# A change to a kernel

A Trainium2 kernel in raw Bass. Each change is traced through the code before it is run; then its result is given, and at the end why.

## The inputs

From the reference program:

~~~python
D_MODEL = 1024
BATCH = 1
SEQ = 512
DEPTH = 1
HGRN_KDIM = 128
HGRN_VDIM = 128
HGRN_HEADS = D_MODEL // HGRN_KDIM
HGRN_WIDTH = HGRN_HEADS * HGRN_KDIM
GLA_CHUNK = 64
SG_CHUNK = 128
SG_GROUP_CH = 128
SG_GROUPS = D_MODEL // SG_GROUP_CH
SG_WIDTH = SG_GROUPS * SG_GROUP_CH
IN_SPLITS = (HGRN_WIDTH, HGRN_WIDTH, HGRN_WIDTH, HGRN_WIDTH, HGRN_WIDTH,
             SG_WIDTH, SG_WIDTH, SG_WIDTH, D_MODEL, D_MODEL)
IN_WIDTH = 5 * HGRN_WIDTH + 3 * SG_WIDTH + 2 * D_MODEL
RMS_EPS = 1e-6
LN_EPS = 1e-5
LB_FLOOR = 1e-20
DEPTH_2 = 2
GRID_W = 64
CTX_LEN = 256
N_MIXERS = 2
BLK = 128
WINDOW = 128
ROPE_BASE = 10000.0
EPS = 1e-6
NEG_INF = -1e30
A_HEADS = 16
A_KV_HEADS = 4
A_GROUP = A_HEADS // A_KV_HEADS
A_HEAD_DIM = 64
A_WIDTH = A_HEADS * A_HEAD_DIM
A_KV_WIDTH = A_KV_HEADS * A_HEAD_DIM
A_IN = A_WIDTH + 2 * A_KV_WIDTH + A_WIDTH
B_HEADS = 16
B_NOPE = 64
B_ROPE = 32
B_V = 64
B_Q_RANK = 256
B_KV_RANK = 128
B_WIDTH = B_HEADS * B_V
_drawn_inputs = setup_inputs
def setup_inputs(seed=0):
    out = dict(first_inputs(seed))
    for name, value in second_inputs(seed + 1).items():
        if name != "x":
            out[name + "_2"] = value
    return out
def setup_inputs(seed=0):
    import zlib
    import numpy as np
    out = dict(_drawn_inputs(seed))
    spreads = {}
    factors = {'gnorm_w': 3.68,
     'ln_w': 5.623,
     'ln_b': 8.0,
     'b_s': 3.073,
     'norm_g_0_2': 8.0,
     'ada_b_0_2': 3.962,
     'a_sinks_0_2': 8.0,
     'norm_g_1_2': 8.0,
     'ada_b_1_2': 5.299,
     'b_q_norm_1_2': 8.0,
     'b_kv_norm_1_2': 8.0}
    for name, (base, spread) in spreads.items():
        noise = np.random.default_rng([zlib.crc32(name.encode()), seed]).standard_normal(out[name].shape)
        drawn = base * np.exp(spread * noise) if base else spread * noise
        out[name] = __import__('jax').numpy.asarray(drawn.astype(out[name].dtype))
    for name, factor in factors.items():
        out[name] = (out[name] * factor).astype(out[name].dtype)
    return out
~~~

## The kernel

This version passes the check below. Parts that the changes do not touch are left out, as marked.

~~~python
import concourse.bass as bass
from concourse import mybir
from contextlib import ExitStack
F32 = mybir.dt.float32
F32R = mybir.dt.float32r
U8 = mybir.dt.uint8
ACT = mybir.ActivationFunctionType
ALU = mybir.AluOpType
AX = mybir.AxisListType
P = 128
D = 1024
KT = D // P
# ... lines 13 to 16 left out
PAIRS = HEADS // 2
GCH = 8
STRIP = 256
RMS_EPS = 1e-6
LN_EPS = 1e-5
# ... lines 22 to 30 stand in the diff
B_QK = B_NOPE + B_ROPE
ALL = C + S
NC = C // P
BLK = 128
NEG_INF = -1e30
EPS = 1e-6
class Phase:
    def __init__(self, before, iters, strips, counted=True):
        self.iters, self.strips = iters, strips
        self.split = [i for i, s in enumerate(strips) if s != "ada"]
        self.n0 = before.n0 + before.iters * len(before.strips) if before else 0
        self.k0 = before.k0 + before.iters * len(before.split) if before else 0
        self.a0 = before.a0 + before.iters * (len(before.strips) - len(before.split)) if before else 0
        self.per = 2 * len(self.split) if counted else 0
        self.t0 = before.t0 + before.iters * before.per if before else 0
# ... lines 46 to 51 left out
    def t(self, it, s):
        return self.per * it + (self.t0 + 2 * sum(i < s for i in self.split) * (self.per > 0))
    def w(self, s):
        return sum(i < s for i in self.split) % 2
    def j(self, s):
        return sum(i < s and i not in self.split for i in range(len(self.strips)))
    def a(self, it, s):
        m = len(self.strips) - len(self.split)
        return m * it + (self.a0 + sum(i < s and i not in self.split for i in range(len(self.strips))))
def block_kernel(nc, t):
    ctx = ExitStack()
    with ctx:
# ... lines 64 to 74 left out
        raw = at("raw", [P, 2, 2048], F32, r_raw)
# ... lines 76 to 93 left out
        ws_sum = at("ws_sum", [P, GCH, P], F32, r_yb + 12 * KB)
# ... lines 95 to 165 left out
        k_b = [at(f"k_b{n}", [P, ALL], F32, b) for n, b in enumerate(
            [r_h + 24 * KB, r_h + 27 * KB, r_ya + 28 * KB, r_ya + 14 * KB])]
        turn_b = [at(f"turn_b{n}", [P, ALL], F32, r_ya + 14 * KB + 3 * KB * n) for n in range(2)]
        prob_b = [at(f"prob_b{n}", [P, ALL], F32, b) for n, b in enumerate(
# ... lines 170 to 172 left out
        r_bc_b = [at(f"r_bc_b{n}", [P, 2, 2, B_V], F32, b) for n, b in enumerate([r_ya + 23 * KB, r_ya + 31 * KB])]
# ... lines 174 to 222 left out
        ada = at("ada", [P, 96], F32, region(384))
        c_sig = at("c_sig", [P, 2, KT], F32, region(64))
        r_gms = region(64)
        g_ms = at("g_ms", [P, 2, 2 * NT], F32, r_gms)
        x0_st = at("x0_st", [P, 3, NT], F32, r_gms)
        c_raw = cols("c_2").tensor[:, ROW["c_2"][0]:ROW["c_2"][0] + 16].rearrange("p (o k) -> p o k", o=2)
# ... lines 229 to 235 stand in the diff
        ln_rows = at("ln_rows", [P, P], F32, r_tmp + 512)
        ln_cols = at("ln_cols", [P, 2 * GCH], F32, r_mv + 64)
        sink8 = at("sink8", [P, A_HEADS], F32, region(64))
        mods = at("mods", [P, 2, KT], F32, region(64))
        ps = ctx.enter_context(nc.psum_tensor("ps", [P, 8, S], F32))
# ... lines 241 to 251 left out
        s_free = sem("s_free")
# ... lines 253 to 257 left out
        s_setup = sem("s_setup")
# ... lines 259 to 290 left out
        s_wsum = sem("s_wsum")
# ... lines 292 to 393 left out
        w_in = t["w_in"][0, :, :].rearrange("(k p) n -> p k n", p=P)
        IN = {n: i * D for i, n in enumerate(
            ("q", "ff", "fb", "i", "ga", "u", "v", "gb", "ma", "mb"))}
        ada0 = t["ada_w_0_2"].rearrange("(k p) n -> p k n", p=P)
        ada1 = t["ada_w_1_2"].rearrange("(k p) n -> p k n", p=P)
# ... lines 399 to 401 left out
        heads = Phase(None, PAIRS, HEAD_STRIPS)
        gates = Phase(heads, GCH // 2, GATE_STRIPS)
        merge = Phase(gates, KT // 2, MERGE_STRIPS)
        outs = Phase(merge, KT // 4, OUT_STRIPS)
# ... lines 406 to 422 left out
        def key_parts(k, i):
            n, lo = P * len(quad_blocks(i)), max(i - 1, NC) * P
            if i < NC or lo == C:
                parts = [(c, k[:, c:min(c + S, n)]) for c in range(0, n, S)]
            else:
                both = bass.AP(tensor=k[:, :].tensor, offset=k[:, :].offset, ap=[k[:, :].ap[0], [lo, 2], [1, C]])
                parts = [(0, both)] + ([(S, k[:, lo + C:lo + n - C])] if n > S else [])
            return parts
        def k_of(a, slot, n=STRIP):
            return a[:, slot, 0:KT * n].rearrange("p (k n) -> p k n", k=KT)
        @block.sync
        def _(sp):
            sp.dma_start(ident[:, :], t["ident"]).then_inc(s_const, 16)
            for n in range(NT):
                sp.dma_start(x_tok[:, n, :], t["x"][0, n * P:(n + 1) * P, :]).then_inc(s_x[n], 16)
            sp.dma_start(k_of(raw, 0), w_in[:, :, IN[HEAD_STRIPS[0]]:IN[HEAD_STRIPS[0]] + STRIP]).then_inc(s_raw[0], 32)
            def load(ph, it, s, src):
                n = ph.n(it, s)
                if s >= 2 or ph.last or not (isinstance(it, int) and it == 0):
                    kinds = (tuple(ph.strips[s - 2:s]) if s >= 2 else
                             tuple(ph.strips[-2:] if not (isinstance(it, int) and it == 0) else ph.last)[s:] + tuple(ph.strips[:s]))
                    splits = sum(k != "ada" for k in kinds)
                    if kinds[0] == "ada":
                        sp.wait_ge(s_ada, ph.a(it, s) - (2 - splits) + 1)
                    else:
                        sp.wait_ge(s_lo, ph.k(it, s) - splits + 1)
                for dst, part in src:
# ... lines 450 to 459 stand in the diff
            heads_it(0, 1)
# ... lines 461 to 477 stand in the diff
                    if kind == "ada":
                        src = ada1[:, :, bass.ds(ca + (4 + merge.j(s)) * STRIP, STRIP)]
                    elif kind in ("ma", "mb"):
                        src = w_in[:, :, bass.ds(c + IN[kind], STRIP)]
                    else:
                        src = (wpa if kind == "pa" else wpb)[:, :, bass.ds(c, STRIP)]
                    load(merge, it, s, [(k_of(raw, s % 2), src)])
            merge_it(0)
            sp.wait_ge(s_yb, GCH)
            sp.wait_ge(s_mix, GCH)
            sp.dma_start(x_again[:, :, :], t["x"][0, :, :].rearrange("(n p) d -> p n d", p=P)).then_inc(s_x2, 16)
            for it in range(1, merge.iters):
                merge_it(it)
            for it in range(outs.iters):
                for s in range(2):
                    load(outs, it, s, [(k_of(raw, s % 2), w_out[:, :, (2 * it + s) * STRIP:(2 * it + s + 1) * STRIP])])
            sp.wait_ge(s_mh, KT)
            sp.wait_ge(s_ml, KT)
            sp.dma_start(c_tok[:, :, :], t["ctx_2"][0, :, :].rearrange("(n p) d -> p n d", p=P)).then_inc(s_in2, 16)
            sp.wait_ge(s_xt, 2 * KT)
            sp.dma_start(cos_a[:, :], t["cos_a"]).then_inc(s_taba, 16)
            sp.dma_start(sin_a[:, :], t["sin_a"]).then_inc(s_taba, 16)
            sp.dma_start(sink8[:, :], t["a_sinks_0_2"].partition_broadcast(P)).then_inc(s_taba, 16)
            def cols_of(w, c, n=STRIP):
                return w.rearrange("(k p) n -> p k n", p=P)[:, :, c:c + n]
            def plain(ph, w, c0):
                for it in range(ph.iters):
                    for s in range(2):
                        load(ph, it, s, [(k_of(raw, s % 2), cols_of(w, c0 + (2 * it + s) * STRIP))])
# ... lines 507 to 509 left out
            sp.wait_ge(s_free, a_g.t0)
            sp.dma_start(mask_a[:, :], t["mask_a"]).then_inc(s_mska, 16)
            def out_strip(n):
                load(a_out, n // 2, n % 2, [(k_of(raw, n % 2), cols_of(t["a_w_o_0_2"], n * STRIP))])
            out_strip(0)
            for g in range(1, A_KV):
                if g == 2:
                    sp.wait_ge(s_asc, 4 * (NC + NT))
                    out_strip(1)
                    out_strip(2)
                for half in range(2):
                    low, up_ = slice(half * A_HD, (half + 1) * A_HD), slice((1 - half) * A_HD, (2 - half) * A_HD)
                    sp.wait_ge(s_aql, 2 * (g - 1) + half + 1)
                    dst = q_sk[g][:, :, :].rearrange("p (m h) s -> p m h s", h=2)[up_, :, half, :]
                    sp.dma_start(dst.bitcast(F32), q_all[low, 2 * g:2 * g + 2, :]).then_inc(s_aqd, 16)
            sp.wait_ge(s_apv, FIRST[A_QUADS])
            sp.dma_start(cos_b[0:B_QK, :], t["cos_b"]).then_inc(s_tabb, 16)
            sp.dma_start(sin_b[0:B_QK, :], t["sin_b"]).then_inc(s_tabb, 16)
            for n in range(4):
                sp.dma_start(cos_b[B_QK + 8 * n:B_QK + 8 * n + 8, :],
                             t["sin_b"][B_NOPE + 8 * (n ^ 1):B_NOPE + 8 * (n ^ 1) + 8, :]).then_inc(s_tabb, 16)
            out_strip(3)
            load(b_in, 0, 0, [(k_of(raw, 0), cols_of(t["b_w_in_1_2"], 0))])
            load(b_in, 0, 1, [(k_of(raw, 1, B_KVR + B_ROPE), cols_of(t["b_w_in_1_2"], B_QR, B_KVR + B_ROPE))])
            plain(b_g, t["b_w_in_1_2"], B_QR + B_KVR + B_ROPE)
            for s in range(2):
                load(b_v, 0, s, [(raw[:, s, 0:D], t["b_w_ukv_1_2"][:, s * D:(s + 1) * D])])
            uq = t["b_w_uq_1_2"].rearrange("(k p) n -> p k n", p=P)
            for m in range(B_HEADS // 2):
                if m >= 2:
                    sp.wait_ge(s_lo, b_up.k0 + m - 1)
                src = uq[:, :, 2 * m * B_QK:(2 * m + 2) * B_QK].rearrange("p k (h c) -> p k h c", h=2)
                dst = raw[:, m % 2, UP:UP + 4 * P].rearrange("p (k h c) -> p k h c", k=2, h=2)
                for h in range(2):
                    sp.dma_start(dst[:, :, h, 0:B_QK], src[:, :, h, :]).then_inc(s_rup[m % 2], 16)
                    sp.dma_start(dst[:, :, h, B_QK:P], src[:, :, h, B_NOPE:B_QK]).then_inc(s_rup[m % 2], 16)
                sp.dma_start(raw[:, m % 2, UP + 4 * P:UP + 6 * P], t["b_w_ukv_1_2"][:, 2 * m * P:(2 * m + 2) * P]).then_inc(s_rup[m % 2], 16)
            plain(b_out, t["b_w_o_1_2"], 0)
            for n in range(NT):
                for h in range(2):
                    sp.wait_ge(s_fe[h], n + 1)
                    sp.dma_start(t["out"][0, n * P:(n + 1) * P, h * S:(h + 1) * S], out_tok[:, n, h * S:(h + 1) * S]).then_inc(s_out, 16)
            sp.wait_ge(s_out, 32 * NT)
        @block.scalar
        def _(act):
            def hi(ph, it, s, used=None, c=slice(0, 2 * D)):
                act.wait_ge(s_raw[s % 2], 16 * ph.n(it, s) + 32 - 16 * (s % 2))
                done = ph.t(it, s) - 2
                if used:
                    act.wait_ge(*used)
                elif not (isinstance(done, int) and done <= 0):
                    act.wait_ge(s_proj, done)
                nc.scalar.activation(w_hi[:, ph.w(s), c], raw[:, s % 2, c], ACT.Copy).then_inc(s_hi, 1)
# ... lines 563 to 567 left out
            for n, name in enumerate(("ln_w", "ln_b")):
                act.dma_start(ln_rows[n * GCH:(n + 1) * GCH, :], t[name].rearrange("a b -> (a b)").rearrange("(k p) -> k p", p=P)).then_inc(s_const, 16)
            act.wait_ge(s_ones, 1)
            nc.scalar.activation(x0_st[:, 2, :], ones[:, 0:NT], ACT.Sqrt).then_inc(s_warm, 1)
            def hi_half(n):
                c = slice(n * D, (n + 1) * D)
                nc.scalar.activation(w_hi[:, 0, c], raw[:, 0, c], ACT.Copy).then_inc((s_hi0, s_hi)[n], 1)
# ... lines 575 to 582 left out
            for n in range(2, NT):
                nc.scalar.activation(x_tok[:, n, :], x_tok[:, n, :], ACT.Copy, scale=x0_st[:, 2, n:n + 1]).then_inc(s_xsa, 1)
# ... lines 585 to 588 left out
            for k in range(KT):
                act.wait_ge(s_xt, k + 1)
                nc.scalar.activation(h_hi[:, k, :], ps[:, k, :], ACT.Copy, scale=cols("norm_w")[:, k:k + 1]).then_inc(s_hh, 1)
            def set_up():
                act.wait_ge(s_wst, 1)
                nc.scalar.activation(wsT[:, :, :].rearrange("p g s -> p (g s)"), ps[:, 4:6, :].rearrange("p a s -> p (a s)"), ACT.Copy).then_inc(s_wst, 1)
                nc.scalar.activation(c_sig[:, :, :], c_raw, ACT.Sigmoid).then_inc(s_setup, 1)
                act.wait_ge(s_lbx, 1)
                nc.scalar.activation(lb_exp[:, :, :], lb_raw[:, :, :], ACT.Exp).then_inc(s_lbx, 1)
            def ada_part(ph, it, s, bank):
                act.wait_ge(s_ada, ph.a(it, s) + 1)
                nc.scalar.activation(ada_mid(ph, it, s)[:, :], ps[:, bank, 0:STRIP], ACT.Copy).then_inc(s_adasb, 1)
            def ada_out(ph, it, s, bank):
                act.wait_ge(s_adasum, ph.a(it, s) + 1)
                nc.scalar.activation(ada[:, bass.ds(4 * ph.a(it, s), 4)], ps[:, bank, STRIP:STRIP + 4],
                                     ACT.Copy).then_inc(s_adaev, 1)
            def head_tiles(it, first):
# ... lines 606 to 616 stand in the diff
                        hi(heads, it, heads.split[x + 1])
                    else:
                        hi(heads, it + 1, 0)
                    for j in range(2):
                        tt = 2 * x + j
                        if not first:
                            gla_act(it - 1, tt)
                        act.wait_ge(s_proj, heads.t(it, s) + j + 1)
                        bank, a, b = ps[:, j, :], tmp[:, 2 * j, :], tmp[:, 2 * j + 1, :]
                        if kind != "i" and not (first and s == 0):
                            act.wait_ge(s_free, heads.t(it, s) + j - 1)
                        if kind == "v":
                            nc.scalar.activation(a, bank, ACT.Square).then_inc(s_sig, 1)
                            if not first:
                                gla_keys(it - 1, tt)
                            act.wait_ge(s_pre, 2 * it + j + 1)
                            nc.scalar.activation(a, b, ACT.Sigmoid).then_inc(s_sig, 1)
                        elif kind in ("ff", "fb"):
                            nc.scalar.activation(a, bank, ACT.Sigmoid)
                            nc.scalar.activation(b, bank, ACT.Sigmoid, scale=-1.0).then_inc(s_sig, 1)
                        elif kind in ("q", "ga"):
# ... lines 638 to 645 stand in the diff
                d, x = [flat(a).rearrange("p (n a b) -> p n a b", a=2, b=b)[:, :, side, :] for a in (dst, src)]
                return nc.scalar.activation(d, x, ACT.Copy)
            def gla_keys(g, tt):
                if tt > 5:
                    return
# ... lines 651 to 656 left out
            def gla_act(g, tt):
                if tt == 0:
                    act.wait_ge(s_ks, g + 1)
                    act.wait_ge(s_y, g + 1)
                    nc.scalar.activation(kb[:, :, :], kb_new[:, :, :], ACT.Copy).then_inc(s_kcopy, 1)
                    nc.scalar.activation(kf[:, :, :], kf_new[:, :, :], ACT.Copy)
# ... lines 663 to 665 left out
                    nc.scalar.activation(a_diag[:, :, :, :].rearrange("p h n s -> p (h n s)"),
                                         ps[:, 2:4, :].rearrange("p a s -> p (a s)"), ACT.Copy).then_inc(s_gcp_act, 1)
                if tt == 7:
                    act.wait_ge(s_gla, 13 * g + 9)
                    nc.scalar.activation(a_128[:, :, :, :].rearrange("p h n s -> p (h n s)"),
                                         ps[:, 2:4, :].rearrange("p a s -> p (a s)"), ACT.Copy).then_inc(s_gcp_act, 1)
                if tt == 8:
                    act.wait_ge(s_gla, 13 * g + 10)
                    nc.scalar.activation(a_256[:, :, :, :].rearrange("p h n s -> p (h n s)"),
                                         ps[:, 2:6, :].rearrange("p a s -> p (a s)"), ACT.Copy).then_inc(s_gcp_act, 1)
# ... lines 676 to 678 left out
                if tt == 10:
# ... lines 680 to 682 left out
                    nc.scalar.activation(qb[:, :, :].rearrange("p h (n c) -> p (h n) c", c=P),
                                         g_ms[:, 0, :].unsqueeze(2).to_broadcast([P, 2 * NT, P]), ACT.Copy).then_inc(s_grs, 1)
            head_tiles(0, True)
            for it in range(1, PAIRS):
                head_tiles(it, False)
            def split_y(g):
                act.wait_ge(s_yb, g + 1)
# ... lines 690 to 696 stand in the diff
                        gla_act(g_last, tt)
# ... lines 698 to 708 stand in the diff
                            nc.scalar.activation(ya_hi[:, k, :], y_a[:, k, :], ACT.Copy).then_inc(s_yah, 1)
                    act.wait_ge(s_proj, gates.t(it, s) + j + 1)
                    if j == 0:
# ... lines 712 to 747 stand in the diff
            act.wait_ge(s_proj, outs.t0)
            for k in range(KT):
                act.wait_ge(s_m, k // 2 + 1)
                nc.scalar.activation(h_hi[:, k, :], merged[:, k, :], ACT.Copy).then_inc(s_mh, 1)
            act.wait_ge(s_yal, KT)
            for k in range(KT):
                act.wait_ge(s_xt, KT + k + 1)
                nc.scalar.activation(xT[:, k, :], ps[:, 2 + k % 4, :], ACT.Copy).then_inc(s_xe, 1)
                if k == 1:
                    hi(outs, 0, 1)
            hi(outs, 1, 0)
            for k in range(KT):
                act.wait_ge(s_ct, k + 1)
                nc.scalar.activation(xcT[:, k, :], ps[:, 6 + k % 2, 0:C], ACT.Copy).then_inc(s_ctx, 1)
# ... lines 762 to 767 left out
            def mod_hi(i, k, n, high, layer, o):
                shift = ada[:, 48 * layer + 2 * k + o:48 * layer + 2 * k + o + 1]
                src, scale = tmp[:, 2 + i % 2, 0:n], mods[:, o, k:k + 1]
                act.wait_ge(s_mt, i + 1)
                if k % 3:
                    if i >= 2:
                        act.wait_ge(s_mlo, i - 1)
                    nc.scalar.activation(ps[:, 6 + i % 2, 0:n], src, ACT.Identity, scale=scale, bias=shift)
                nc.scalar.activation(high, src, ACT.Identity, scale=scale, bias=shift).then_inc(s_mhi, 1)
# ... lines 777 to 790 left out
            hi(outs, 1, 1)
# ... lines 792 to 795 left out
            hi(a_q, 0, 0)
# ... lines 797 to 799 left out
            hi(a_q, 0, 1)
# ... lines 801 to 804 left out
            def order(phases):
                return [(ph, it, s) for ph in phases for it in range(ph.iters) for s in range(len(ph.split))]
# ... lines 807 to 814 left out
            def a_stage(g, piece):
                if piece == 0:
                    if g >= 2:
                        act.wait_ge(s_asc, 4 * (NC + NT) * (g - 1))
                    nc.scalar.activation(kh_sk[g][:, :], k_all[:, g, :], ACT.Copy).then_inc(s_akh, 1)
                else:
# ... lines 821 to 823 left out
                    nc.scalar.activation(heads_of[r, :, half, :], q_all[r, 2 * g:2 * g + 2, :], ACT.Copy).then_inc(s_aqh, 1)
# ... lines 825 to 851 left out
            def a_even(c):
# ... lines 853 to 855 left out
                nc.scalar.activation(pT[c % 4][:, :], ps[:, 4, :], ACT.Copy).then_inc(s_aph, 1)
            def a_split(g):
                act.wait_ge(s_akl, A_KV)
                act.wait_ge(s_aout, (NC + NT) * (g + 1))
                for k in (2 * g, 2 * g + 1):
                    nc.scalar.activation(a_hi(k), q_all[:, k, :], ACT.Copy).then_inc(s_agh, 1)
# ... lines 862 to 913 left out
            for j in range(2):
                act.wait_ge(s_mt, 4 * KT + j + 1)
                nc.scalar.activation(cq_hi[:, j, :], ps[:, 6 + j, :], ACT.Copy).then_inc(s_mhi, 1)
# ... lines 917 to 920 left out
            for n, (ph, it, s) in enumerate(seq):
# ... lines 922 to 927 left out
                if n == 0:
                    act.wait_ge(s_mt, 4 * KT + 3)
                    nc.scalar.activation(ckv_hi[:, :], ps[:, 6:8, :].rearrange("p a s -> p (a s)")[:, 0:ALL], ACT.Copy).then_inc(s_mhi, 1)
            hi(b_v, 0, 1, (s_proj, b_v.t0), slice(0, UP))
            def up_hi(m):
# ... lines 933 to 936 left out
                nc.scalar.activation(w_hi[:, m % 2, c], raw[:, m % 2, c], ACT.Copy).then_inc(s_hi, 1)
# ... lines 938 to 942 left out
            def b_copy(c):
# ... lines 944 to 946 left out
                nc.scalar.activation(pT_b[c % 4][:, :], ps[:, 4 + c % 2, :], ACT.Copy).then_inc(s_bcp, 1)
            def b_split(j):
                act.wait_ge(s_bout, 2 * j + 2)
                nc.scalar.activation(b_hi[:, j, :], g_lat[:, j, :], ACT.Copy).then_inc(s_boh, 1)
            up_hi(0)
            for nv in range(1, 2 * B_KEYS, 2):
                act.wait_ge(s_vp, nv + 1)
                nc.scalar.activation(vb[:, nv % B_KEYS, nv // B_KEYS * S:(nv // B_KEYS + 1) * S], ps[:, 1, :],
                                     ACT.Copy).then_inc(s_vba, 1)
                if nv == 1:
                    up_hi(1)
            for x in range(B_QUADS + 1):
# ... lines 959 to 970 left out
                if x >= B_QUADS - 3 and x < B_QUADS - 1:
                    n = x - (B_QUADS - 3)
                    hi(b_out, 0, n, (s_up, 6 * (7 + n)))
            b_split(KT - 1)
            nc.scalar.activation(f_inv[:, 0, :], ones[:, 0:NT], ACT.Sqrt)
            for k in range(KT):
                if k in (2, 4):
                    hi(b_out, 1, k // 2 - 1)
                if k == NT + 1:
                    act.wait_ge(s_ft, 1)
                    for n in range(NT):
                        nc.scalar.activation(out_tok[:, n, 0:S], ps[:, 2 + n, :], ACT.Copy).then_inc(s_fcp, 1)
# ... lines 983 to 990 left out
            for n in range(NT):
                half = out_tok[:, n, 0:S]
                nc.scalar.activation(half, half, ACT.Copy, scale=f_inv[:, 2, n:n + 1]).then_inc(s_fe[0], 1)
        @block.gpsimd
        def _(pool):
            def lo(ph, it, s, c=slice(0, 2 * D)):
                pool.wait_ge(s_hi, ph.k(it, s) + 1)
                for a in range(c.start, c.stop, S):
                    p = slice(a, min(a + S, c.stop))
                    last = nc.gpsimd.tensor_tensor(w_lo[:, ph.w(s), p], raw[:, s % 2, p], w_hi[:, ph.w(s), p].bitcast(F32),
                                                   ALU.subtract)
                last.then_inc(s_lo, 1)
            nc.gpsimd.memset(cT[:, :], 0.0).then_inc(s_czero, 1)
            nc.gpsimd.memset(ones[:, :], 1.0).then_inc(s_ones, 1)
            for n in range(2):
                c = slice(n * D, (n + 1) * D)
                pool.wait_ge((s_hi0, s_hi)[n], 1)
                nc.gpsimd.tensor_tensor(w_lo[:, 0, c], raw[:, 0, c], w_hi[:, 0, c].bitcast(F32),
                                        ALU.subtract).then_inc((s_lo0, s_lo)[n], 1)
            for s in heads.split[1:]:
                lo(heads, 0, s)
            for it in range(1, PAIRS):
                for s in heads.split:
                    lo(heads, it, s)
            lo(gates, 0, 0)
            lo(gates, 0, 2)
            def split_y(g):
                pool.wait_ge(s_ybh, g + 1)
                nc.gpsimd.tensor_tensor(yb_lo[:, g, :], tmp[:, 3, :], yb_hi[:, g, :].bitcast(F32), ALU.subtract).then_inc(s_ybl, 1)
            for g in range(GCH):
                if g:
                    split_y(g - 1)
                if 1 <= g < GCH - 1:
                    lo(gates, (g + 1) // 2, 2 * ((g + 1) % 2))
                elif g:
                    lo(merge, 0, 0)
                if g >= 6:
                    for k in range(4 * (g - 6), 4 * (g - 6) + 4):
                        pool.wait_ge(s_yah, k + 1)
                        nc.gpsimd.tensor_tensor(ya_lo[:, k, :], y_a[:, k, :], ya_hi[:, k, :].bitcast(F32), ALU.subtract).then_inc(s_yal, 1)
            split_y(GCH - 1)
            for it in range(0, merge.iters):
                for s in merge.split[1:]:
                    lo(merge, it, s)
                lo(merge, it + 1, 0)
# ... lines 1036 to 1038 left out
            for n in range(1, 4):
                lo(outs, n // 2, n % 2)
            def strips(*phases):
                for ph in phases:
                    for it in range(ph.iters):
                        for s in range(2):
                            lo(ph, it, s)
            strips(a_q)
            strips(a_kv, a_g)
            lo(a_out, 0, 0)
# ... lines 1049 to 1084 left out
            for x in range(A_QUADS):
# ... lines 1086 to 1089 left out
                if g + 1 < A_KV:
                    if i == 0:
                        k_low(g + 1)
                    elif i <= 2:
                        q_low(g + 1, i - 1)
                elif 1 <= i <= 3:
                    a_split(i - 1)
            a_split(A_KV - 1)
            for n in range(1, 4):
                lo(a_out, n // 2, n % 2)
            lo(b_in, 0, 0)
            lo(b_in, 0, 1)
            lo(b_g, 0, 0)
            lo(b_g, 0, 1)
            for n in range(2, 4):
                lo(b_g, n // 2, n % 2)
# ... lines 1106 to 1133 left out
        def _(dve):
# ... lines 1135 to 1149 left out
            v.tensor_copy(ln_cols[:, :], ps[:, 7, P:P + 2 * GCH]).then_inc(s_vec, 1)
# ... lines 1151 to 1155 left out
            def set_up():
# ... lines 1157 to 1166 left out
                dve.wait_ge(s_setup, 1)
                dve.wait_ge(s_czero, 1)
                v.tensor_tensor(cT[:, 0:2 * KT].rearrange("p (k o) -> p o k", o=2), c_raw, c_sig[:, :, :],
                                ALU.mult).then_inc(s_setup, 1)
                pairs = ident[:, :].rearrange("p (q r) -> p r q", r=32)[:, 0:2, :]
                v.tensor_reduce(pick2[:, :], pairs, AX.X, ALU.add).then_inc(s_setup, 1)
# ... lines 1173 to 1177 left out
            def gla_double(g, l):
# ... lines 1179 to 1183 left out
                else:
                    src = tot_a if l % 2 == 0 else tot_b
# ... lines 1186 to 1223 left out
            def head_tiles(it, first):
                g = it - 1
                sig = 12 * it
                for x, s in enumerate(heads.split):
                    kind = HEAD_STRIPS[s]
                    for j in range(2):
# ... lines 1230 to 1250 left out
                        elif kind == "ga":
                            sig += 1
                            dve.wait_ge(s_sig, sig)
                            v.tensor_tensor(y_a[:, bass.ds(2 * it + j, 1), :], bank, a, ALU.mult).then_inc(s_free, 1)
                        elif kind == "v":
# ... lines 1256 to 1262 left out
                            v.tensor_tensor(vs[:, 2 * j:2 * j + 2, bass.ds(it * STRIP, STRIP)],
                                            bank.rearrange("p (n c) -> p n c", c=STRIP),
                                            a.rearrange("p (n c) -> p n c", c=STRIP), ALU.mult).then_inc(s_free, 1)
                            dve.wait_ge(s_free, heads.t(it, s) + j + 1)
                            for n in range(2 * j, 2 * j + 2):
                                v.bn_stats(v_bn[:, n, bass.ds(6 * it, 6)], vs[:, n, bass.ds(it * STRIP, STRIP)])
                        elif kind == "i":
                            dve.wait_ge(s_proj, heads.t(it, s) + j + 1)
                            v.tensor_copy(v_tok[:, 2 * j:2 * j + 2, :],
                                          bank.rearrange("p (n c) -> p n c", c=STRIP)).then_inc(s_free, 1)
# ... lines 1273 to 1281 left out
                    if kind == "fb":
                        dve.wait_ge(s_free, heads.t(it, s) + 2)
# ... lines 1284 to 1302 left out
            def combine(g):
# ... lines 1304 to 1309 left out
                dve.wait_ge(s_free, gates.t0 + 2 * g + 2)
# ... lines 1311 to 1322 left out
            def offsets():
                dve.wait_ge(s_lnp, 16)
                dve.wait_ge(s_wsum, 2)
                for g in range(GCH):
                    last = v.scalar_tensor_tensor(bs_all[:, g, :], ws_sum[:, g, :], ln_cols[:, GCH + g:GCH + g + 1], bs_all[:, g, :],
                                                  ALU.mult, ALU.add)
                link(last)
            dve.wait_ge(s_free, gates.t0)
            for g in range(GCH):
# ... lines 1332 to 1354 left out
            combine(GCH - 1)
            base_m = chain["n"]
            def merge_dve(it):
                for x, s in enumerate(merge.split):
                    for j in range(2):
                        col = bass.ds(2 * it + j, 1)
                        if x in (0, 2):
                            dve.wait_ge(s_sigm, 4 * it + x + j + 1)
                            dve.wait_ge(s_free, merge.t(it, s) + j)
                            dve.sem_inc(s_free, 1)
                        elif x == 1:
                            dve.wait_ge(s_proj, merge.t(it, s) + j + 1)
                            v.tensor_tensor(merged[:, col, :], ps[:, j, :], tmp[:, j, :], ALU.mult).then_inc(s_free, 1)
                        else:
                            dve.wait_ge(s_proj, merge.t(it, s) + j + 1)
# ... lines 1370 to 1376 stand in the diff
            chain["n"] = base_m + 2 * merge.iters
            def residual(tiles):
                for k in tiles:
                    dve.wait_ge(s_xe, k + 1)
                    dve.wait_ge(s_proj, outs.t0 + k + 1)
# ... lines 1382 to 1384 left out
            def modulation(layer, g):
                a = ada[:, 48 * layer:48 * layer + 48].rearrange("p (m k o) -> p m k o", m=3, o=2)
# ... lines 1387 to 1472 left out
            for it in range(a_q.iters):
                for s in range(2):
                    for j in range(2):
# ... lines 1476 to 1478 left out
                        src = ps[:, 4, j * C:(j + 1) * C] if m in (2, 3) else ps[:, 2 * j + 1, 0:C]
                        v.tensor_copy(q_all[:, m, 0:C], src).then_inc(s_free, 1)
# ... lines 1481 to 1490 left out
            for j in range(2):
                dve.wait_ge(s_proj, a_kv.t(0, 1) + j + 1)
                dst = va[:, NC:NC + NT, :] if j == 0 else va[:, 0:NC, :]
                src = ps[:, 2 * j:2 * j + (2, 1)[j], :].rearrange("p a s -> p (a s)").rearrange("p (n c) -> p n c", c=STRIP)
                v.tensor_copy(dst, src).then_inc(s_free, 1)
# ... lines 1496 to 1512 left out
            def a_max(x, h):
# ... lines 1514 to 1519 left out
                src = ps[:, 2 * (u % 2):2 * (u % 2) + 2, :].rearrange("p a s -> p (a s)")[:, 0:n]
# ... lines 1521 to 1669 left out
            def b_max(x, u):
# ... lines 1671 to 1674 left out
                src = ps[:, 2 * (n % 2):2 * (n % 2) + 2, :].rearrange("p a s -> p (a s)")[:, 0:ALL]
# ... lines 1676 to 1719 left out
        def _(pe):
# ... lines 1721 to 1751 left out
            def weight_sums():
                pe.wait_ge(s_wst, 2)
                for a in range(2):
                    last = mm(ps[:, 4 + a, :], ones[:, :], wsT[:, 4 * a:4 * a + 4, :].rearrange("p g s -> p (g s)"), start=True, stop=True)
                last.then_inc(s_wsum, 1)
# ... lines 1757 to 1779 left out
            def ada_strip(ph, it, s, bank):
                a = ph.a(it, s)
                pe.wait_ge(s_raw[s % 2], 16 * ph.n(it, s) + 32 - 16 * (s % 2))
                if not (isinstance(a, int) and a < 1):
                    pe.wait_ge(s_adaev, a)
                w = k_of(raw, s % 2)
                for k in range(KT):
                    q = k % 4 * 32
                    last = mm(ps[q:q + 32, bank, 0:STRIP], cT[:, 2 * k:2 * k + 32], w[:, k, :], start=(k < 4), stop=(k >= 4))
                last.then_inc(s_ada, 1)
            def ada_sum(ph, it, s, bank):
                pe.wait_ge(s_adasb, ph.a(it, s) + 1)
                for m in range(2):
                    last = mm(ps[:, bank, STRIP + 2 * m:STRIP + 2 * m + 2], ada_mid(ph, it, s)[:, m * P:(m + 1) * P], pick2[:, :],
                              start=True, stop=True)
                last.then_inc(s_adasum, 1)
            def gla(g, step):
# ... lines 1797 to 1803 left out
                elif step <= 7:
# ... lines 1805 to 1809 left out
                    elif step > 2:
                        pe.wait_ge(s_gcp_dve, 9 * g + step - 2)
                    k = kb_new if step == 1 else k_two
                    for h in range(2):
                        for n in range(NT):
                            tk = slice(n * P, (n + 1) * P)
                            q = q_two[:, h, tk]
                            q = bass.AP(tensor=q.tensor, offset=q.offset, ap=[q.ap[0], [2 * b, P // (2 * b)], [2 * S + b, 2], [1, b]])
                            o = ps[:, 2 + 2 * (step % 2) + h, tk].rearrange("p (m a b) -> p m a b", a=2, b=b)
                            last = mm(o, k[:, h, tk], q, start=True, stop=True)
                elif step == 8:
# ... lines 1821 to 1828 left out
                elif step == 9:
# ... lines 1830 to 1837 left out
                elif step == 10:
                    pe.wait_ge(s_gcp_act, 3 * g + 3)
                    for h in range(2):
                        for n in range(NT):
# ... lines 1842 to 1845 left out
                            for i, (m, a) in enumerate(att):
                                last = mm(out, v_tok[:, m, h * P:(h + 1) * P], a, start=(i == 0), stop=(i == 3))
                elif step == 11:
# ... lines 1849 to 1853 left out
                    pe.wait_ge(s_grs, 2 * g + 2)
                    for h in range(2):
                        for n in range(NT):
                            last = nc.tensor.transpose(ps[:, 4 + h, n * P:(n + 1) * P], qb[:, h, n * P:(n + 1) * P], ident[:, :])
                last.then_inc(s_gla, 1)
# ... lines 1859 to 1868 stand in the diff
                        if first and tt == 0:
                            first_tile()
                            turn_weights()
                        else:
                            project(heads, it, s, j, kind in ("v", "i"))
                        if not first:
# ... lines 1875 to 1882 stand in the diff
            def mix(g):
                if g == 0:
                    pe.wait_ge(s_vs, NT)
                    pe.wait_ge(s_wst, 2)
                    pe.wait_ge(s_adaev, gates.a0)
                else:
                    pe.wait_ge(s_yb, g)
                for n in range(NT):
# ... lines 1891 to 1897 stand in the diff
                        gla(PAIRS - 1, 0)
                    if tt <= 11:
                        gla(PAIRS - 1, tt + 1)
# ... lines 1901 to 1922 stand in the diff
                    pe.wait_ge(s_xe, k - 3)
                for n in range(NT):
                    last = nc.tensor.transpose(ps[:, 2 + k % 4, n * P:(n + 1) * P], x_again[:, n, k * P:(k + 1) * P], ident[:, :])
                last.then_inc(s_xt, 1)
            pe.wait_ge(s_ml, KT)
            def spread(bank, c, roots):
                for n, r in enumerate(roots):
# ... lines 1930 to 1951 left out
            for a, x in enumerate((x_sq2, x_sq1)):
# ... lines 1953 to 1959 left out
            def project2(ph, it, s, j, lat, ctx_, c, kt=KT, k_n=STRIP, ready=None):
                pe.wait_ge(s_lo, ph.k(it, s) + 1)
                pe.wait_ge(s_free, ph.t(it, s) + j - 1)
                wh, wl = k_of(w_hi, s % 2, k_n), k_of(w_lo, s % 2, k_n)
# ... lines 1964 to 1972 left out
            def both(ph, ready=None):
                for it in range(ph.iters):
# ... lines 1975 to 1977 left out
            def weigh3(out, ph, s, c, x, k, kt=KT, k_n=STRIP):
                wh, wl = k_of(w_hi, s % 2, k_n), k_of(w_lo, s % 2, k_n)
# ... lines 1980 to 2289 left out
    def rotary(dim, heads, ahead=0):
# ... lines 2291 to 2321 left out
~~~

## The check

Each version is built for the chip and then run in the instruction-level simulator with its race detector on. The run must end, and the outputs must be finite and agree with the reference within bounds. A version can fail by a data race, a semaphore race, a deadlock, NaN or inf, wrong values, a read of memory that it has not written, or a refusal by the build. The simulator fills memory that was never written with NaN and refuses most reads of bytes that still belong to an earlier tile.

## Change 1, to the kernel above

~~~diff
--- before.py
+++ after.py
@@ -22,9 +22,11 @@
 LB_FLOOR = 1e-20
 GELU_A = 2.0 * 0.7978845608028654
 GELU_B = GELU_A * 0.044715
-HEAD_STRIPS = ("q", "v", "ff", "ada", "fb", "i", "ada", "ga")
-GATE_STRIPS = ("u|gb", "ada", "u|gb", "ada")
-MERGE_STRIPS = ("ma", "pa", "ada", "mb", "ada", "pb")
+HEAD_STRIPS = ("q", "v", "ff", "ada", "ada", "fb", "i", "ada", "ada", "ga")
+GATE_STRIPS = ("u|gb", "u|gb")
+MERGE_STRIPS = ("ma", "pa", "ada", "ada", "mb", "pb")
+HEAD_ADA, HEAD_SUM = {(1, 1): 3, (2, 0): 4, (5, 0): 7, (6, 0): 8}, {(2, 0): 3, (2, 1): 4, (5, 1): 7, (6, 1): 8}
+MERGE_ADA, MERGE_SUM = {(0, 0): 2, (1, 0): 3}, {(0, 1): 2, (1, 1): 3}
 OUT_STRIPS = ("o", "o")
 A_HEADS, A_KV, A_HD, A_GROUP = 16, 4, 64, 4
 B_HEADS, B_NOPE, B_ROPE, B_V, B_QR, B_KVR = 16, 64, 32, 64, 256, 128
@@ -229,7 +231,7 @@
         cT = at("cT", [P, 2 * KT + 32], F32, region(192))
         ada_sb = [at(f"ada_sb{n}", [P, STRIP], F32, b) for n, b in enumerate((r_s + 10 * KB, r_yb + 4 * KB, r_s + 16 * KB))]
         def ada_mid(ph, it, s):
-            return ada_sb[0 if ph is heads else 1 if ph is gates and it == 0 else 2]
+            return ada_sb[0 if ph is heads else 2]
         pick2 = at("pick2", [P, 2], F32, region(32))
         v_stat = at("v_stat", [P, NT, 2], F32, r_mv)
         v_rstd = at("v_rstd", [P, NT], F32, r_mv + 32)
@@ -450,10 +452,11 @@
                     sp.dma_start(dst, part).then_inc(s_raw[s % 2], 16 * (2 // len(src)))
             def heads_it(it, s0=0):
                 for s, kind in list(enumerate(HEAD_STRIPS))[s0:]:
-                    c = heads.a(it, s) * STRIP if kind == "ada" else it * STRIP + IN[kind]
-                    if not isinstance(it, int):
-                        c = sp.snap(c)
-                    src = (ada0 if kind == "ada" else w_in)[:, :, bass.ds(c, STRIP)]
+                    if kind == "ada":
+                        n = heads.a(it, s)
+                        src = (ada0 if n < 12 else ada1)[:, :, n % 12 * STRIP:(n % 12 + 1) * STRIP]
+                    else:
+                        src = w_in[:, :, it * STRIP + IN[kind]:(it + 1) * STRIP + IN[kind]]
                     load(heads, it, s, [(k_of(raw, s % 2), src)])
             sp.dma_start(wsT[:, :, :], t["w_s"][0, :, :, :].rearrange("g t s -> t g s")).then_inc(s_ws, 16)
             sp.dma_start(masks_f[:, :, :], t["masks"].rearrange("l p s -> p l s")).then_inc(s_mskf, 16)
@@ -461,17 +464,11 @@
             sp.dma_start(bs_all[:, :, :].rearrange("p g t -> p (g t)"), t["b_s"].rearrange("o g t -> o (g t)").partition_broadcast(P)).then_inc(s_lnp, 16)
             for it in range(1, PAIRS):
                 heads_it(it)
-            def ada_cols(ph, it, s):
-                n = ph.a(it, s)
-                return (ada0 if n < 12 else ada1)[:, :, n % 12 * STRIP:(n % 12 + 1) * STRIP]
             for it in range(gates.iters):
-                for s, kind in enumerate(GATE_STRIPS):
-                    if kind == "ada":
-                        load(gates, it, s, [(k_of(raw, s % 2), ada_cols(gates, it, s))])
-                    else:
-                        g = 2 * it + s // 2
-                        load(gates, it, s, [(k_of(raw, s % 2)[:, :, h * P:(h + 1) * P],
-                                             w_in[:, :, IN[n] + g * P:IN[n] + (g + 1) * P]) for h, n in enumerate(("u", "gb"))])
+                for s in range(2):
+                    g = 2 * it + s
+                    load(gates, it, s, [(k_of(raw, s)[:, :, h * P:(h + 1) * P],
+                                         w_in[:, :, IN[n] + g * P:IN[n] + (g + 1) * P]) for h, n in enumerate(("u", "gb"))])
             def merge_it(it):
                 c, ca = it * STRIP, 2 * it * STRIP
                 for s, kind in enumerate(MERGE_STRIPS):
@@ -606,11 +603,6 @@
                 sig = 13 * it
                 for s, kind in enumerate(HEAD_STRIPS):
                     if kind == "ada":
-                        if first and s == 3:
-                            act.wait_ge(s_wsum, 1)
-                            nc.scalar.activation(ws_sum[:, :, :].rearrange("p g s -> p (g s)"), ps[:, 4:6, :].rearrange("p a s -> p (a s)"),
-                                                 ACT.Copy).then_inc(s_wsum, 1)
-                        ada_part(heads, it, s, 6 + heads.j(s))
                         continue
                     x = heads.split.index(s)
                     if x + 1 < NSPLIT_H:
@@ -638,8 +630,14 @@
                             nc.scalar.activation(a, bank, ACT.Sigmoid).then_inc(s_sig, 1)
                         if not first and kind != "v":
                             gla_keys(it - 1, tt)
-                        if j == 0 and s in (4, 7):
-                            ada_out(heads, it, s - 1, 6 + heads.j(s - 1))
+                        if (s, j) in HEAD_SUM:
+                            ada_out(heads, it, HEAD_SUM[s, j], 6 + heads.j(HEAD_SUM[s, j]) % 2)
+                        if (s, j) in HEAD_ADA:
+                            if first and s == 1:
+                                act.wait_ge(s_wsum, 1)
+                                nc.scalar.activation(ws_sum[:, :, :].rearrange("p g s -> p (g s)"), ps[:, 4:6, :].rearrange("p a s -> p (a s)"),
+                                                     ACT.Copy).then_inc(s_wsum, 1)
+                            ada_part(heads, it, HEAD_ADA[s, j], 6 + heads.j(HEAD_ADA[s, j]) % 2)
                     if first and s == 0:
                         set_up()
             def side_of(dst, src, b, side):
@@ -690,7 +688,7 @@
                 nc.scalar.activation(yb_hi[:, g, :], tmp[:, 3, :], ACT.Copy).then_inc(s_ybh, 1)
             g_last = PAIRS - 1
             for g in range(GCH):
-                it, s = g // 2, 2 * (g % 2)
+                it, s = g // 2, g % 2
                 for j in range(2):
                     tt = 2 * g + j
                     if tt <= 10:
@@ -698,11 +696,6 @@
                     if tt == 0:
                         act.wait_ge(s_ln, 1)
                         nc.scalar.activation(v_rstd[:, :], v_stat[:, :, 1], ACT.Sqrt).then_inc(s_ln, 1)
-                    if j == 0:
-                        nxt = (gates, it, 2) if s == 0 else (gates, it + 1, 0) if it + 1 < gates.iters else (merge, 0, 0)
-                        hi(*nxt)
-                        if g:
-                            split_y(g - 1)
                     if tt >= 12:
                         act.wait_ge(s_y, PAIRS + 1)
                         for k in (2 * (tt - 12), 2 * (tt - 12) + 1):
@@ -712,36 +705,34 @@
                         act.wait_ge(s_free, gates.t(it, s) - 1)
                         nc.scalar.activation(tmp[:, 0, :], ps[:, 0, :], ACT.Square).then_inc(s_sigg, 1)
                         gla_keys(g_last, tt)
+                        hi(*((gates, (g + 1) // 2, (g + 1) % 2) if g + 1 < GCH else (merge, 0, 0)))
                         act.wait_ge(s_preg, g + 1)
                         nc.scalar.activation(tmp[:, 0, :], tmp[:, 1, :], ACT.Sigmoid).then_inc(s_sigg, 1)
+                        if g:
+                            split_y(g - 1)
                     else:
                         act.wait_ge(s_free, gates.t(it, s))
                         nc.scalar.activation(tmp[:, 2, :], ps[:, 1, :], ACT.Sigmoid).then_inc(s_sigg, 1)
                         gla_keys(g_last, tt)
-                    if j == 0 and g:
-                        ada_out(gates, (g - 1) // 2, 2 * ((g - 1) % 2) + 1, 6)
-                ada_part(gates, it, s + 1, 6)
             split_y(GCH - 1)
-            ada_out(gates, gates.iters - 1, 3, 6)
             def merge_act(it):
                 for s, kind in enumerate(MERGE_STRIPS):
                     if kind == "ada":
-                        ada_part(merge, it, s, 7 - merge.j(s))
                         continue
                     x = merge.split.index(s)
                     if x < 3:
                         hi(merge, it, merge.split[x + 1])
                     else:
                         hi(merge, it + 1, 0)
-                    if kind in ("ma", "mb"):
-                        for j in range(2):
+                    for j in range(2):
+                        if kind in ("ma", "mb"):
                             act.wait_ge(s_proj, merge.t(it, s) + j + 1)
                             act.wait_ge(s_free, merge.t(it, s) + j - 1)
                             nc.scalar.activation(tmp[:, x + j, :], ps[:, j, :], ACT.Sigmoid).then_inc(s_sigm, 1)
-                            if j == 1 and s == 3:
-                                ada_out(merge, it, 2, 7)
-                    elif s == 5:
-                        ada_out(merge, it, 4, 6)
+                        if (s, j) in MERGE_SUM:
+                            ada_out(merge, it, MERGE_SUM[s, j], 7 - merge.j(MERGE_SUM[s, j]))
+                        if (s, j) in MERGE_ADA:
+                            ada_part(merge, it, MERGE_ADA[s, j], 7 - merge.j(MERGE_ADA[s, j]))
             act.wait_ge(s_ybl, GCH)
             for it in range(0, merge.iters):
                 merge_act(it)
@@ -1370,7 +1361,7 @@
                             v.tensor_tensor(tmp[:, 2 + j, :], ps[:, j, :], tmp[:, 2 + j, :], ALU.mult).then_inc(s_dve, 1)
                             dve.wait_ge(s_dve, 2 * it + base_m + j + 1)
                             v.tensor_tensor(merged[:, col, :], merged[:, col, :], tmp[:, 2 + j, :], ALU.add).then_inc(s_free, 1)
-                dve.wait_ge(s_free, merge.t(it, 4) + 2)
+                dve.wait_ge(s_free, merge.t(it, 5) + 2)
                 dve.sem_inc(s_m, 1)
             for it in range(0, merge.iters):
                 merge_dve(it)
@@ -1859,10 +1850,6 @@
             def head_tiles(it, first):
                 for s, kind in enumerate(HEAD_STRIPS):
                     if kind == "ada":
-                        if first and s == 3:
-                            weight_sums()
-                            pe.wait_ge(s_setup, 3)
-                        ada_strip(heads, it, s, 6 + heads.j(s))
                         continue
                     for j in range(2):
                         tt = 2 * heads.split.index(s) + j
@@ -1875,8 +1862,13 @@
                             if tt == 0:
                                 gla(it - 1, 0)
                             gla(it - 1, tt + 1)
-                        if j == 0 and s in (4, 7):
-                            ada_sum(heads, it, s - 1, 6 + heads.j(s - 1))
+                        if (s, j) in HEAD_SUM:
+                            ada_sum(heads, it, HEAD_SUM[s, j], 6 + heads.j(HEAD_SUM[s, j]) % 2)
+                        if (s, j) in HEAD_ADA:
+                            if first and s == 1:
+                                weight_sums()
+                                pe.wait_ge(s_setup, 3)
+                            ada_strip(heads, it, HEAD_ADA[s, j], 6 + heads.j(HEAD_ADA[s, j]) % 2)
             head_tiles(0, True)
             for it in range(1, PAIRS):
                 head_tiles(it, False)
@@ -1891,7 +1883,7 @@
                     last = mm(ps[:, 7, n * P:(n + 1) * P], vs[:, n, g * P:(g + 1) * P], wsT[:, g, :], start=True, stop=True)
                 last.then_inc(s_mix, 1)
             for g in range(GCH):
-                it, s = g // 2, 2 * (g % 2)
+                it, s = g // 2, g % 2
                 for j in range(2):
                     tt = 2 * g + j
                     if tt == 0:
@@ -1901,22 +1893,20 @@
                     project(gates, it, s, j, False)
                     if j == 0 and g:
                         mix(g - 1)
-                        ada_sum(gates, (g - 1) // 2, 2 * ((g - 1) % 2) + 1, 6)
-                ada_strip(gates, it, s + 1, 6)
             mix(GCH - 1)
-            ada_sum(gates, gates.iters - 1, 3, 6)
             pe.wait_ge(s_yal, KT)
             pe.wait_ge(s_ybl, GCH)
             for it in range(0, merge.iters):
                 for s, kind in enumerate(MERGE_STRIPS):
                     if kind == "ada":
-                        ada_strip(merge, it, s, 7 - merge.j(s))
                         continue
                     for j in range(2):
-                        if j == 1 and s in (3, 5):
-                            ada_sum(merge, it, s - 1, 7 - merge.j(s - 1))
                         x_hi, x_lo = {"pa": (ya_hi, ya_lo), "pb": (yb_hi, yb_lo)}.get(kind, (h_hi, h_lo))
                         project(merge, it, s, j, False, x_hi, x_lo)
+                        if (s, j) in MERGE_SUM:
+                            ada_sum(merge, it, MERGE_SUM[s, j], 7 - merge.j(MERGE_SUM[s, j]))
+                        if (s, j) in MERGE_ADA:
+                            ada_strip(merge, it, MERGE_ADA[s, j], 7 - merge.j(MERGE_ADA[s, j]))
             pe.wait_ge(s_x2, 16)
             for k in range(KT):
                 if k >= 4:
~~~

### Trace

1. Hunks in order.
- Strip tuples: heads grows to 10 strips, gates shrinks to 2, merge is reordered. Four placement dictionaries appear.
- `ada_mid`: gates' private `ada_sb[1]` is dropped.
- sync `heads_it`: the source of an ada strip is picked from `ada0` or `ada1`.
- sync gates: two loads per trip, slots `s` = 0, 1.
- scalar heads: `ws_sum` copy, `ada_part` and `ada_out` move, banks 6 and 7.
- scalar gates: `s = g % 2`, `hi` moves after the Square, `split_y` after the second Sigmoid, ada calls removed.
- scalar merge: ada calls move into the `j` loop.
- vector: `merge.t(it, 4)` becomes `merge.t(it, 5)`.
- tensor heads, gates, merge: the same placements for `ada_strip` and `ada_sum`; gates uses `g % 2`.
- No hunk touches the `pool` block.

2. Heads numbering. `split` is [0,1,2,5,6,9]. Raw slots `s % 2` are 0,1,0,1,0,1 and `w(s)` gives 0,1,0,1,0,1, so the high, low and raw slots agree. Ada strips 3,4,7,8 use slots 1,0,1,0. `n0` for gates is 40, which is even, so the `s_raw` formula `16 * n + 32 - 16 * (s % 2)` still counts 32 per load of a slot. Numbering holds.

3. Does `load` in heads overwrite a slot too early? Trip 0:
- s=3 follows v, ff and waits `s_lo` >= 3-2+1 = 2, v finished.
- s=4 has kinds ff, ada and waits `s_lo` >= 3, ff finished.
- s=5 has ada, ada and waits `s_ada` >= 2-2+1 = 1.
- s=6 waits `s_ada` >= 2.
- s=7 waits `s_lo` >= 4, s=8 `s_lo` >= 5, s=9 `s_ada` >= 3.

Trip 1, s=0 has ada, ga and waits `s_ada` >= 4. Trip 3 has the same form with 12 added. Each wait names the previous user of the slot.

4. Ada indices. Heads makes 4 per trip, `a` = 0..15. For n=11 the source is `ada0` columns 2816:3072; for n=12 it is `ada1` columns 0:256; n=15 ends at 1024. Merge has `a0` = 16, and its source offset `4 + merge.j(s)` plus 2 per trip gives strips 4..11 of `ada1`. All 24 strips are covered once. `mix(0)` waits `s_adaev` >= `gates.a0` = 16, which the last heads sum at (6,1) makes reachable.

5. Can the ada chain in heads stall? PE at (1,1) issues strip 3; scalar at (1,1) takes `ada_part`. At (2,0) PE issues sum 3, whose `s_adasb` is already on its way, then strip 4 waits `s_adaev` >= 1. Scalar at (2,0) issues `ada_out(3)` before `ada_part(4)`, so that wait is met. (2,1) closes strip 4; (5,0), (5,1), (6,0), (6,1) do the same for 7 and 8. Scalar `hi` for fb needs load 5, needing strip 3, issued by PE one tile group earlier. No cycle follows from these lines. Other users of banks 6 and 7 in the omitted steps cannot be checked.

6. Merge numbering. `split` is [0,1,4,5]; `merge.t(it, 5)` is base + 6, so `+ 2` gives 8 per trip, the count `s_m` needs. Strip 2 at (0,0) writes bank 7 after `mix(7)`; PE has waited `s_ybl` >= GCH, which follows the vector combine through `s_yb` and `s_ybh`. Load s=4 waits the first ada of the trip, load s=5 the second. The placement is consistent.

7. Gates on the queues that the diff changes. With `GATE_STRIPS` of length 2, `split` is [0,1]. Heads gives k0 = 4*6 = 24 and t0 = 48. Sync loads (0,0) and (0,1) into slots 0 and 1. Scalar's high parts: (0,0) is made at the end of heads, taking `s_hi` to 25. At g=0, `hi(gates, 0, 1)` takes it to 26. At g=1, `hi(gates, 1, 0)` would take it to 27.

8. Who makes the low parts? The pool block does, and it reads:
`lo(gates, 0, 0)`
`lo(gates, 0, 2)`
then inside the loop `lo(gates, (g + 1) // 2, 2 * ((g + 1) % 2))`.
The index 2 was the second split of the old four-strip tuple. Does `gates` still accept it as the second? By the counting in `t`, `w` and `lo`'s use of `ph.k`, strip s sits at `sum(i < s for i in self.split)`. For s=2 and split [0,1] that is 2, where the old split [0,2] gave 1. The body of `k` is omitted, but the loads' and the scalar queue's arithmetic only fit this count. So `lo(gates, 0, 2)` runs `pool.wait_ge(s_hi, 24 + 2 + 1)`, value 27. It would also address `w(2)` = 0 and raw slot 0, where strip (0,1) lives in slot 1.

9. Can `s_hi` reach 27 with pool standing there? Pool has finished `lo(gates, 0, 0)`, so `s_lo` is 25. Sync's load (1,0) waits `s_lo` >= 26-2+1 = 25 and proceeds, so the raw data are not the obstacle. Scalar, however, issues `hi(gates, 1, 0)` in g=1, j=0 only after `act.wait_ge(s_proj, gates.t(it, s) + j + 1)`, which is 50+0+1 = 51, and after the Square. The third high part therefore needs the first projection of strip (0,1).

10. Can PE give that projection? `project` is omitted; its sibling `project2` opens with `pe.wait_ge(s_lo, ph.k(it, s) + 1)`, and projection needs `w_lo` slot 1. For (0,1) that is `s_lo` >= 26. The only source of the 26th increment is pool's stalled `lo(gates, 0, 2)`. The loop is pool waits `s_hi` 27, scalar waits `s_proj` 51, PE waits `s_lo` 26, back to pool. Before the change, index 2 waited `s_hi` 26, met at g=0, so the old code passed this point.

11. Does the hunk's move of `hi` matter? In the old order `hi` stood before the `s_proj` wait of j=0; there scalar could have reached 27 at g=1 unless an earlier wait held it. In the new order it is behind that wait, so no escape is left. Pool is in-order, as the Trainium skill's page on the Tensor engine says of the GPSIMD queue's instructions per core, and nothing later in its stream can overtake the wait. The vector queue's omitted gate lines cannot add to `s_hi` or `s_lo` as printed.

12. Weighing. Heads and merge numbering, ada sources and ada hand-offs close. The unchanged pool indices against the new `gates.split` form a cycle on every schedule, at the second gate strip, before any wrong low part could be computed. The forecast is a stop with pool, scalar and PE blocked.

Verdict before the run: it deadlocks (chance of passing: 3 in 100).

### Result

The version deadlocked.

~~~text
DeadlockException: Deadlock detected!
simulate(): machine quiescent with 18 timeline(s) still parked — deadlock:
  core 0 I-1023: parked on SemWait { wait: SyncWait { sync_type: semaphore, id: 104, ant_name: Some("s_proj"), wait_mode: sem_ge_imm, wait_value: Some(51), wait_reg: None }, receive_overhead_ns: 4 }
  core 0 I-2690: parked on SemWait { wait: SyncWait { sync_type: semaphore, id: 102, ant_name: Some("s_hi"), wait_mode: sem_ge_imm, wait_value: Some(27), wait_reg: None }, receive_overhead_ns: 35 }
  core 0 I-317: parked on SemWait { wait: SyncWait { sync_type: semaphore, id: 103, ant_name: Some("s_lo"), wait_mode: sem_ge_imm, wait_value: Some(26), wait_reg: None }, receive_overhead_ns: 0 }
[cut]
~~~

## Trying a fix

Steps 8 to 10 found it: I-2690 is the pool at `s_hi` 27 in `lo(gates, 0, 2)`, I-1023 the scalar queue at `s_proj` 51, I-317 likely sync's load (1,1) at `s_lo` 26. Both stale pool indices, before and inside the loop, need the two-strip numbering.

~~~diff
--- before.py
+++ after.py
@@ -1005,5 +1005,5 @@
                     lo(heads, it, s)
             lo(gates, 0, 0)
-            lo(gates, 0, 2)
+            lo(gates, 0, 1)
             def split_y(g):
                 pool.wait_ge(s_ybh, g + 1)
@@ -1013,5 +1013,5 @@
                     split_y(g - 1)
                 if 1 <= g < GCH - 1:
-                    lo(gates, (g + 1) // 2, 2 * ((g + 1) % 2))
+                    lo(gates, (g + 1) // 2, (g + 1) % 2)
                 elif g:
                     lo(merge, 0, 0)
~~~

With index 1 the pool waits `s_hi` 26, supplied at g=0, reads raw slot 1 and supplies `s_lo` 26 to the projection. Later strips follow the same numbering, and merge already takes its indices from `merge.split`. The remaining risk is a stale gate index in the left-out vector lines, or a race that the stop hid once `split_y` follows the Sigmoid. The printed counts close, so a pass is likely. Chance of passing: 84 in 100.

The patched version passed the check.

The run confirms that the fault is cured: the gate calls in the pool block now take only strip indices 0 and 1, and the run ends, in the simulator; the patched version was not run on a chip. No wait is added, and nothing of the change is given up. The two edited lines were tested together, so the run does not show what either gives alone. The vector gate lines that the forecast doubted are left out, and the check met no fault from them.

## Why change 1 failed

The rule comes from the code: a wait can be met only by an increment that does not depend on it. Before the change the old tuple protected the pool lines, because position 2 was its second split and the wait counted one earlier strip. A chip would likely hang too, since the skill page on debugging hangs lists unsatisfiable semaphore waits as a cause; not run.

The trace in hindsight. The verdict was right, and steps 8 to 10 decided it.

Step 3 is false in "Trip 3 has the same form with 12 added". Per trip, `s_ada` waits grow by 4 and `s_lo` waits by 6. Trip 3 therefore adds 12 and 18 to trip 0's waits, and its s=0 load waits `s_ada` >= 12, which is 8 above trip 1's 4. Step 1 is false in placing scalar's `split_y` "after the second Sigmoid": the diff puts it in the j = 0 branch, after the first Sigmoid of the strip, while the second Sigmoid belongs to j = 1. The verdict does not rest on either slip.

Steps 8 and 10 rested on left-out bodies, those of `k` and `project`. The printed 27 and 26 settle the count. The deadlock left open step 5's doubt about other users of banks 6 and 7. The patched version passed with the same placements, so the check found no conflict there.

To carry over. When a change shortens or renumbers a strip tuple whose positions set semaphore counts, recompute the waits and the buffer slots of every queue that indexes it, including blocks the diff leaves untouched, such as the pool block here.
